# A change to a kernel

A Trainium2 kernel in Tile. Each change is traced through the code before it is run; then its result is given, and at the end why.

## The inputs

From the reference program:

~~~python
D_MODEL = 1024
BATCH = 1
SEQ = 512
DEPTH = 1
HEAD_DIM = 64
N_HEADS = D_MODEL // HEAD_DIM
NSA_HEADS = N_HEADS // 2
SWA_HEADS = N_HEADS - NSA_HEADS
NSA_KV = 2
NSA_GROUP = NSA_HEADS // NSA_KV
SWA_KV = 2
SWA_GROUP = SWA_HEADS // SWA_KV
MIX_WIDTH = (NSA_HEADS + SWA_HEADS) * HEAD_DIM
SWA_WINDOW = 128
NSA_WINDOW = 512
CMP_LEN = 32
CMP_STRIDE = 16
CMP_HIDDEN = 256
SLC_BLOCK = 64
SLC_TOPK = 16
NSA_BRANCHES = 3
BAND_QBLOCK = 128
SLC_QCHUNK = 64
D_FF = 2816
CONV_WIDTH = 3
ROPE_THETA = 10000.0
RMS_EPS = 1e-6
NEG = -1e30
BIG = 1e9
IN_SIZES = [
    NSA_HEADS * HEAD_DIM,
    NSA_KV * HEAD_DIM, NSA_KV * HEAD_DIM,
    NSA_KV * HEAD_DIM, NSA_KV * HEAD_DIM,
    NSA_KV * HEAD_DIM, NSA_KV * HEAD_DIM,
    NSA_HEADS * NSA_BRANCHES,
    SWA_HEADS * HEAD_DIM,
    SWA_KV * HEAD_DIM, SWA_KV * HEAD_DIM,
]
IN_WIDTH = int(sum(IN_SIZES))
IN_SPLITS = [int(v) for v in np.cumsum(IN_SIZES)[:-1]]
DEPTH_2 = 2
BLOCK_Q = 128
EPS = 1e-6
NEG_INF = -1e30
def setup_inputs(seed=0):
    out = dict(first_inputs(seed))
    for name, value in second_inputs(seed + 1).items():
        if name != "x":
            out[name + "_2"] = value
    return out
def setup_inputs(seed=0):
    import zlib
    import numpy as np
    out = dict(_drawn_inputs(seed))
    spreads = {}
    factors = {'swa_sinks': 6.745,
     'conv_b': 2.997,
     'l0_mla_q_a_norm_2': 8.0,
     'l0_mla_kv_a_norm_2': 2.849,
     'l0_mla_q_norm_2': 8.0,
     'l0_mla_k_norm_2': 8.0,
     'l1_fox_q_norm_2': 4.805,
     'l1_fox_k_norm_2': 5.897}
    for name, (base, spread) in spreads.items():
        noise = np.random.default_rng([zlib.crc32(name.encode()), seed]).standard_normal(out[name].shape)
        drawn = base * np.exp(spread * noise) if base else spread * noise
        out[name] = __import__('jax').numpy.asarray(drawn.astype(out[name].dtype))
    for name, factor in factors.items():
        out[name] = (out[name] * factor).astype(out[name].dtype)
    return out
~~~

## The kernel

This version passes the check below. Parts that the changes do not touch are left out, as marked.

~~~python
from contextlib import ExitStack
import numpy as np
import concourse.bass as bass
import concourse.tile as tile
from concourse import mybir
F32 = mybir.dt.float32
F32R = mybir.dt.float32r
I32 = mybir.dt.int32
AF = mybir.ActivationFunctionType
OP = mybir.AluOpType
AX = mybir.AxisListType
PSUM = bass.MemoryType.PSUM
S = 512
D = 1024
DFF = 2816
FT = DFF // 128
NT = S // 128
EPS = 1e-6
NEG = -1e30
CHUNK = 1024
# ... lines 21 to 25 left out
    qn, kc, vc, ks, vs, kw, vw, gn, qw, ksw, vsw = np.cumsum(
        [0, 512, 128, 128, 128, 128, 128, 128, 24, 512, 128])
# ... lines 28 to 96 left out
def pack(w, groups):
    out = []
    for cols, kc in groups:
        nk = w.shape[0] // 128
        a = np.asarray(w)[:, cols].reshape(nk, 128, len(cols))
        for k0 in range(0, nk, kc):
            out.append(np.ascontiguousarray(a[k0:k0 + kc].transpose(1, 0, 2)))
    return out
def stream(o, name, chunks):
    SHAPES[name] = [c.shape[1:] for c in chunks]
# ... lines 107 to 112 stand in the diff
W1A, W1B = ((0, .5), (.1, .5), (.3, .6)), ((0, .5), (.5, 1), (0, .3))
WAIT1H, WAIT1N, ACT_FROM1 = 4, 3, 2
LEAD2, SHARE2 = 45000, 13000
# ... lines 116 to 126 left out
def ff_groups():
    half = FT // 2
    at = [0, 2] + list(range(3, half + 1, 2))
    return [[[h * half + f for f in range(a, b)] for a, b in zip(at[:-1], at[1:])] for h in range(2)]
def pack_ffn(o, n, gate, up, down):
    r = np.arange(128)
    w = np.concatenate([gate, up], 1)
    half = DFF // 2
# ... lines 135 to 151 left out
def prepare(a):
# ... lines 153 to 159 left out
    w1 = one["cmp_w1"].reshape(2, 32, 64, 256)
# ... lines 161 to 172 left out
    for kind, n in PLAN1:
        if kind in kinds:
# ... lines 175 to 194 left out
    for kind, n in PLAN2:
# ... lines 196 to 238 left out
class Stream:
    def __init__(self, c, name, hi=("act",), lo=("dve",), first=0, ahead=False):
        self.c, self.ap, self.shapes, self.hi, self.lo, self.ahead = c, c.A[name], SHAPES[name], hi, lo, ahead
        self.at, self.n, self.ready, self.first, self.place = 0, 0, [], first, {}
    def fetch(self):
        with self.c.tc.high_priority(offset=self.first):
            self.split()
    def split(self):
# ... lines 247 to 251 left out
        raw = c.wp.tile([128, CHUNK], F32, name="wraw", tag="wraw", bufs=2)
        nc.sync.dma_start(raw[:, :e], src)
        if self.n in self.place:
            hi, lo = self.place[self.n]()
        else:
            hi = c.wp.tile([128, CHUNK], F32R, name="whi", tag="whi", bufs=2)
            lo = c.wp.tile([128, CHUNK], F32R, name="wlo", tag="wlo", bufs=2)
# ... lines 259 to 262 left out
        eng = nc.vector if self.lo[self.n % len(self.lo)] == "dve" else nc.gpsimd
# ... lines 264 to 266 left out
    def load(self, kk, cols, hold=False):
        if not self.ready:
            self.fetch()
        if self.ahead and not self.ready[1:] and not hold and self.n < len(self.shapes):
            self.fetch()
        shape, parts = self.ready.pop(0)
        assert shape == (kk, cols), (shape, kk, cols)
        return parts
class Core:
# ... lines 276 to 281 left out
        self.sp = pool("scratch")
    def t(self, i, shape=(128, S), dt=F32, bufs=2):
        return self.sp.tile(list(shape), dt, name=f"t{i}", tag=f"t{i}", bufs=bufs)
    def small(self, name, shape, dt=F32, bufs=2, pool=None):
        return (pool or self.sp).tile(list(shape), dt, name=name, tag="s_" + name, bufs=bufs)
# ... lines 287 to 289 left out
    def con(self, name):
        t, o, w = CON[name]
        return self.cons[t][:, o:o + w]
# ... lines 293 to 295 left out
    def mm(self, out, lhsT, rhs, start, stop, **k):
        self.nc.tensor.matmul(out, lhsT=lhsT, rhs=rhs, start=start, stop=stop, **k)
    def mm3(self, out, a, b, start, stop, **k):
        self.mm(out, a[0], b[0], start, False, **k)
        self.mm(out, a[1], b[0], False, False, **k)
        self.mm(out, a[0], b[1], False, stop, **k)
    def setup(self):
# ... lines 303 to 306 left out
        self.cons = {}
        nc.sync.dma_start(self.vecs, A["vecs"])
        self.bias = self.cp.tile([128, 2], F32, name="bias")
# ... lines 310 to 316 stand in the diff
        if not self.next:
            self.ahead(*a, **k)
        st, xs, fill = self.next
        self.next = None
        if not self.x:
            self.x = [self.xp.tile([128, S], F32, name=f"x{k}") for k in range(8)]
            for k in range(8):
                self.nc.sync.dma_start(self.x[k], self.A["xt"][k])
                if k in (0, 3):
                    st.fetch()
            self.load_con(self.cp, "con0")
            self.ident = self.con("ident")
        return st, xs, fill
    def manual(self, on):
        if on and not self.ordered:
            e = mybir.EngineType
            self.ordered = ExitStack()
            self.ordered.enter_context(self.tc.manual_schedule(engines={e.PE, e.DVE, e.Activation, e.Pool}))
        if not on and self.ordered:
            self.ordered.close()
            self.ordered = None
# ... lines 338 to 350 stand in the diff
    def square_acc(self, acc, src, first, eng="pool", s=ALL):
        nc = self.nc
        if first:
            nc.scalar.activation(acc[:, s], src[:, s], AF.Square)
            return
# ... lines 356 to 381 stand in the diff
        filled = set()
        def steps(ks, s):
            ks = [k for k in ks if (k, s.start) not in filled]
            filled.update((k, s.start) for k in ks)
            def step(i):
                if i < len(ks):
                    k = ks[i]
                    if xs[k] is None:
                        xs[k] = [self.xsp.tile([128, S], F32R, name="x" + n, tag="xs", bufs=16) for n in "hl"]
                    if self.pending:
                        self.pending(k, s)
# ... lines 393 to 407 left out
        def fill(ks, s):
            for _ in steps(ks, s):
                pass
        fill.steps = steps
        return xs, fill
    def squares(self):
        nc = self.nc
        self.pending = None
        acc = [self.sp.tile([128, S], F32, name="acc", tag="acc", bufs=1), self.t(0)]
# ... lines 417 to 419 left out
    def dense(self, st, outs, kc, xs, fill=None, split=0):
        n, nk = len(outs), len(xs)
        held = []
        for k0 in range(0, nk, kc):
            ks = range(k0, min(k0 + kc, nk))
            at = k0 // kc
# ... lines 426 to 430 left out
            if fill and at == 1 < split:
                fill([k for ks, _ in held for k in ks], HALVES[0])
            if at + 1 < split:
                continue
            for s in HALVES if len(held) > 1 else [ALL]:
                if fill:
                    fill([k for ks, _ in held for k in ks], s)
                for ks, (wh, wl) in held:
                    for k in ks:
                        x = [t[:, s] for t in xs[k]]
                        for o in range(n):
# ... lines 442 to 450 stand in the diff
        for k0 in range(0, nk, kc):
            kk = min(kc, nk - k0)
            wh, wl = st.load(kk, cols)
            if fill:
                fill(range(k0, k0 + kk), ALL)
            for k in range(kk):
                xh, xl = xs[k0 + k]
                for i in range(NT):
                    s = slice(128 * i, 128 * (i + 1))
                    a = k0 + k
                    first = a == 0 and (cols > 256 or i % 2 == 0)
                    self.mm(outs[i], xh[:, s], wh[:, k], first, False, skip_group_check=True)
# ... lines 463 to 471 stand in the diff
            bank = lambda: pp.tile([128, S], F32, name="mm", tag="mm", bufs=8)
            st, xs, fill = self.begin(gain, name, first=FIRST)
            if post:
                st.place[2] = st.place[len(st.shapes) - 1] = lambda: [
                    fp.tile([128, CHUNK], F32R, name="w" + n, tag="w" + n) for n in "hl"]
                self.norm_bank = bank
# ... lines 478 to 482 left out
            def activate(grp, ps):
                rb = got["rb"]
                for n, f in enumerate(grp):
# ... lines 486 to 500 left out
                    else:
# ... lines 502 to 504 left out
                        nc.vector.tensor_tensor(a, ps[2 * n + 1], rb, op=OP.mult)
                        nc.vector.tensor_tensor(a, a, gt, op=OP.mult)
                    hi = fp.tile([128, S], F32R, name="ah", tag="act", bufs=22)
                    lo = fp.tile([128, S], F32R, name="al", tag="act", bufs=22)
                    nc.scalar.copy(hi, a)
                    nc.vector.tensor_tensor(lo, a, hi.bitcast(F32), op=OP.subtract)
                    act.append((hi, lo))
            def first(grp, ps):
                self.manual(True)
                self.go(self.dense(st, ps, 2, xs, fill, 3 if post else 2))
# ... lines 515 to 524 stand in the diff
                    ps = [bank() for _ in range(2 * len(grp))]
                    if half == n == 0:
                        first(grp, ps)
                        continue
                    self.go(self.dense(st, ps, CHUNK // (128 * len(ps)), xs))
                    activate(grp, ps)
                if half == 1:
                    self.table(ACT_EXP, got["last"])
                elif conv:
                    self.ropecs = self.rope_table(self.cp)
                if half == 1 and post:
                    acc = self.sp.tile([128, S], F32, name="acc", tag="acc", bufs=1)
                def done(m, ps, s=ALL):
# ... lines 538 to 555 left out
    def down_last(self, st, ps, act, norm, y, acc):
        nc = self.nc
        nk = len(act)
        held = []
        out = [[ps[2 * h + n // 2][:, 256 * (n % 2):256 * (n % 2) + 256] for n in range(4)] for h in range(2)]
        def add(k, w, n, h):
# ... lines 562 to 564 left out
        for k0 in range(0, nk, 2):
# ... lines 566 to 569 left out
            for k in (k0, k0 + 1):
                for n in range(4):
                    for h in range(2):
                        add(k, w, n, h)
        def products(p, h):
            for n in (2 * p, 2 * p + 1):
                for k, w in held:
                    add(k, w, n, h)
        def done(p, h, stage):
            s = HALVES[h]
            for n in (2 * p, 2 * p + 1):
                if stage == 0:
                    nc.vector.tensor_tensor(y[4 + n][:, s], y[4 + n][:, s], out[h][n], op=OP.add)
                if stage == 1:
# ... lines 584 to 634 stand in the diff
            eng.tensor_tensor(self.x[k][:, s], self.x[k][:, s], y[k][:, s], op=OP.add)
        self.pending = add
        return half
# ... lines 638 to 641 left out
        self.pp = es.enter_context(self.tc.tile_pool(name=name + "ps", bufs=1, space=PSUM))
        return es
    BANKS = dict(mm=3, s=2, t=2, o=1)
    def bank(self, tag="mm"):
        return self.pp.tile([128, S], F32, name="ps_" + tag, tag=tag, bufs=self.BANKS[tag])
    def stacked(self, src, tag, bufs=2):
# ... lines 648 to 654 left out
    def doubled(self, src, tag, bufs=2):
        nc = self.nc
        k = self.ap.tile([128, 2, S], F32R, name=tag, tag=tag, bufs=bufs)
        lo = self.ap.tile([128, S], F32R, name=tag + "l", tag=tag + "l", bufs=min(bufs, 2))
# ... lines 659 to 668 left out
    def softmax(self, scores, spans, mask, scale, sink=None, mult=None, qscale=None):
# ... lines 670 to 673 left out
        at = 0
# ... lines 675 to 685 left out
    def weigh(self, p, m, spans, scale, sink, mult, qscale):
        nc = self.nc
        mx, neg, sm, tmp = (m[:, NT * j:NT * j + NT] for j in range(4))
# ... lines 689 to 694 left out
        at = 0
# ... lines 696 to 707 left out
        at = 0
# ... lines 709 to 715 left out
    def go(self, gen):
        while True:
            try:
                next(gen)
            except StopIteration as e:
                return e.value
# ... lines 722 to 738 left out
    def later(self, wait, step):
        self.due.append([wait, step])
# ... lines 741 to 765 left out
    PT_AT = {0: 0, 1: 512, 3: 896, 2: 1024}
# ... lines 767 to 805 left out
    def split_v(self, v, ps, n, rt=None):
        nc = self.nc
        hi, lo = v[:, :n, 0], v[:, :n, 1]
        ps = ps[:, :64 * n].rearrange("p (h d) -> p h d", d=64)
# ... lines 810 to 829 left out
    def add_x(self, m, ps, s=ALL):
# ... lines 831 to 843 left out
    def held_chunks(self, st, *at):
        for n in at:
            st.place[n % len(st.shapes)] = lambda: [t[:, :CHUNK] for t in self.new_pt()]
    def out_last(self, st, os, done):
        ps = [self.bank(t) for t in ("mm", "mm", "mm", "s", "s", "t", "t", "o")]
        held = [st.load(1, D) for _ in os]
# ... lines 850 to 865 left out
        nc.vector.tensor_tensor(a, ps, crb, op=OP.mult)
# ... lines 867 to 869 left out
    def blocks(self, src, ty):
# ... lines 871 to 885 left out
        for c in range(2):
            hi, lo = [self.yp.tile([128, S], F32R, name="z" + n, tag="y", bufs=8) for n in "hl"]
# ... lines 888 to 898 left out
    def hidden_t(self, hid):
        nc = self.nc
        pt = self.bank("t")
        for k in range(2):
            nc.tensor.transpose(pt[:, 64 * k:64 * k + 64], hid[:, 128 * k:128 * k + 128], self.ident[0:64, 0:64])
        h = [self.ap.tile([128, 2, 64], F32R, name="hid" + n, tag="hid" + n, bufs=2) for n in "hl"]
        src = pt[:, :128].rearrange("p (k c) -> p k c", k=2)
        nc.scalar.copy(h[0], src)
        nc.vector.tensor_tensor(h[1], src, h[0].bitcast(F32), op=OP.subtract)
        return h
# ... lines 909 to 916 stand in the diff
            val = lambda ty, kv: (lambda j: v[:, j, 2 * ty + kv].rearrange("p s d -> p (s d)"))
            got, os, done, y = {}, {}, [], [None] * 8
            g = self.small("g", [128, 4, NT, 24], bufs=1, pool=self.ap)
            gz, ge, gd, gate = (g[:, j] for j in range(4))
            def early(_):
# ... lines 922 to 929 stand in the diff
                nc.vector.tensor_tensor(vc, ps[1], rb, op=OP.mult)
                got["zk"] = self.blocks(self.rope_pair(ps[0], crb, srb), 0)
                got["zv"] = self.blocks(vc, 1)
            def values(_):
                ps = [self.bank(t) for t in "ttss"]
                rt = got["rt"]
                yield from self.dense_tok(st, [b[:, :408] for b in ps], 2, xs, 408)
                for i in range(NT):
                    self.split_v(v[:, i], ps[i], 6, rt[:, i:i + 1])
                    nc.vector.tensor_scalar(gz[:, i], ps[i][:, 384:408], rt[:, i:i + 1], None, op0=OP.mult)
# ... lines 940 to 1011 left out
            def banded_finish(n):
                p, a = divmod(n, 2)
                if a == 0:
                    os["b", p] = self.yp.tile([128, S], F32, name="o", tag="y", bufs=8)
                po = self.bank("o")
                for j in range(NT):
                    e = min(S, 128 * j + 256)
                    for s in range(2):
                        self.mm(po[:, 128 * j:e], val(2, a)(j), got["pt", n][s][:, 256 * j:256 * j + e - 128 * j],
                                s == 0 and j == 0, s == 1 and j == NT - 1, skip_group_check=True)
                    yield 2 * (e - 128 * j)
                self.fold(os["b", p], po, a)
                norm("b", p, a, "rs")
            def norm(kind, p, a, name):
                done.append(kind)
                if a == 0:
                    return
                if p == 0:
                    got["acc"] = self.sp.tile([128, S], F32, name="acc", tag="acc", bufs=1)
# ... lines 1031 to 1042 stand in the diff
                if a == br == 0:
                    got["e"] = yield from self.compressed_soft(q, p, got["kcr"], gate)
                h = p + 4 * a
                got["w", n] = yield from self.softmax(
                    lambda out, i, k0, k1: self.qk(out, q, k, a, i, k0, k1), self.CAUSAL, self.cmask, 0.125,
                    mult=gate[:, :, 3 * h + 1 + br])
            def gated_turn(n):
# ... lines 1050 to 1052 left out
                got["pt", n] = yield from self.causal_pt(got["w", n])
            def gated_finish(n):
                p, a, br = n // 4, n // 2 % 2, n % 2
                if br == 0:
                    if a == 0:
                        os["n", p] = self.yp.tile([128, S], F32, name="o", tag="y", bufs=8)
# ... lines 1059 to 1078 left out
            self.go(lane)
            o = [self.split_o(os["n", n], self.vec("o_norm", n), *(("q", 3) if n else ("k", 2))) for n in range(4)]
            acc = self.sp.tile([128, S], F32, name="acc", tag="acc", bufs=1)
            z = [None] * 8
            t = {}
            def second(m, ps, s=ALL, stages=(0, 1, 2)):
                if 0 in stages:
                    t[m] = self.t(m % 2)
                    nc.vector.tensor_tensor(t[m][:, s], ps, got["rs2"][:, s], op=OP.mult)
# ... lines 1088 to 1094 stand in the diff
                        nc.scalar.activation(acc, z[m], AF.Square)
                if 2 in stages and m:
                    (nc.gpsimd if s.start else nc.vector).tensor_tensor(acc[:, s], acc[:, s], self.sq[m % 2][:, s], op=OP.add)
            self.ahead("ffn_pre", "w1_ff", lo=["pool"] * 2 + ["dve"] * 98, first=FIRST)
            self.sq = {}
# ... lines 1100 to 1120 stand in the diff
            for n in range(2):
                c = slice(128 * n, 128 * n + 128)
                for k in range(4):
                    self.mm3(ps[p, h][:, 256 * n:256 * n + 256], (w[2 + p][0][:, k, c], w[2 + p][1][:, k, c]),
                             [t[:, HALVES[h]] for t in os[k]], k == n == 0, k == 3, skip_group_check=True)
# ... lines 1126 to 1132 stand in the diff
        mx = self.small("cm", [128, 2, NT, 2], bufs=2, pool=self.ap)
        cm = self.con("cmpm").rearrange("p (i c) -> p i c", i=NT)
        cv = self.con("cmpv").rearrange("p (i c) -> p i c", i=NT)
        for a in range(2):
            own = slice(64 * a, 64 * a + 64)
            ps = self.bank("s")
            for i in range(NT):
                s = slice(128 * i, 128 * i + 128)
                c = slice(32 * a, 32 * a + 32)
                out = ps[:, 32 * i:32 * i + 32]
                self.mm(out, q[:, a, s], kcr[:, 0, c], i == 0, False, skip_group_check=True)
# ... lines 1144 to 1150 left out
        nc.scalar.activation(e, e, AF.Exp, scale=0.125)
# ... lines 1152 to 1187 left out
        cs = pool.tile([128, S], F32, name="ropecs")
# ... lines 1189 to 1209 left out
    def rotate(self, t, cs):
        nc = self.nc
        a, b = slice(64, 96), slice(96, 128)
# ... lines 1213 to 1215 left out
        nc.vector.tensor_tensor(t[a], t[a], u[a], op=OP.add)
    def normed_latent(self, vs, gain):
        nc = self.nc
# ... lines 1219 to 1225 stand in the diff
            if len(vs) == 1:
                h = [self.yp.tile([128, S], F32R, name=gain + n, tag="y", bufs=8) for n in "hl"]
            else:
                h = [self.ap.tile([128, S], F32R, name=gain + n, tag=gain + n, bufs=len(vs)) for n in "hl"]
            nc.scalar.copy(h[0], v)
            nc.vector.tensor_tensor(h[1], v, h[0].bitcast(F32), op=OP.subtract)
            out.append(h)
        return out
    def mla_sb(self):
        nc, A = self.nc, self.A
        with self.pools("mla", ACT_FROM2):
            st, xs, fill = self.begin("l0_attn", "w2", lo=LO2, ahead=True)
# ... lines 1238 to 1245 left out
            nc.vector.tensor_scalar(far, self.ident, -NEG, None, op0=OP.mult)
            nc.vector.tensor_scalar(nones, self.con("ones")[:, 0:1], -1.0, None, op0=OP.mult)
            nc.vector.tensor_copy(hot8, self.con("hot8"))
            cs = self.ropecs
# ... lines 1250 to 1252 left out
            ps = [self.bank(t) for t in ("mm", "mm", "mm", "o")]
            self.manual(True)
            self.go(self.dense(st, ps, 2, xs, fill, 3))
# ... lines 1256 to 1268 stand in the diff
            cq = []
            for i in range(2):
                v = self.ap.tile([128, S], F32, name="cq", tag="kn", bufs=4)
                nc.vector.tensor_tensor(v, ps[i], rb, op=OP.mult)
                cq.append(v)
            ckv = self.ap.tile([128, S], F32, name="ckv", tag="kn", bufs=4)
            nc.vector.tensor_tensor(ckv, ps[2], rb, op=OP.mult)
            kr = self.ap.tile([128, S], F32, name="kr")
            nc.vector.tensor_tensor(kr[64:128], ps[3][64:128], rb[64:128], op=OP.mult)
# ... lines 1278 to 1283 left out
            os, qk, wt, pt, vm, kn, misc, done = {}, {}, {}, {}, {}, {}, {}, []
# ... lines 1285 to 1299 left out
            def stick_finish(h):
                p, a = divmod(h, 2)
                if a == 0:
                    os[4 + p] = self.yp.tile([128, S], F32, name="o", tag="y", bufs=8)
# ... lines 1304 to 1307 left out
            def latent_keys(_):
# ... lines 1309 to 1328 left out
                vv, r8, tmp = self.t(0)[0:8], self.t(1)[0:8], self.t(2)[0:8]
# ... lines 1330 to 1393 left out
            def finish(h):
                if h % 2 == 0:
                    os[h // 2] = self.yp.tile([128, S], F32, name="o", tag="y", bufs=8)
                po = self.bank("o")
                yield from self.causal_pv(po, pt["m", h], lambda j: vm[j, h // 4][:, h % 4].rearrange("p s d -> p (s d)"))
                self.fold(os[h // 2], po, h % 2)
                done.append(h)
# ... lines 1401 to 1431 left out
        sp = self.new_pt()
# ... lines 1433 to 1440 left out
        nc.scalar.activation(f, f, AF.Exp, scale=-1.0)
        nc.scalar.activation(f, f, AF.Ln, bias=1.0)
# ... lines 1443 to 1447 left out
        banks, z, sp, f, scores = soft
# ... lines 1449 to 1470 left out
    def fox(self):
        nc, A = self.nc, self.A
        with self.pools("fox", ACT_FROM3):
# ... lines 1474 to 1480 left out
            def norm():
                acc = self.squares()
                ps = self.bank("t")
                token["rt"] = self.rstd_tok(ps, acc, D)
                nc.vector.tensor_scalar(er, ps[:, :NT], EPS / D, EPS * EPS, op0=OP.mult, op1=OP.add)
# ... lines 1486 to 1500 left out
                nc.vector.scalar_tensor_tensor(z[:, i], ps[i][:, 320:336], token["rt"][:, i:i + 1],
                                               self.vec("fb", 0, 16), op0=OP.mult, op1=OP.add)
# ... lines 1503 to 1535 left out
            def project(n):
# ... lines 1537 to 1541 left out
                def first():
                    w = rms(sq)
                    def second():
                        normed(f, w)
                        qk[n] = self.doubled(f, "k", 2) if n % 2 else self.stacked(f, "q", 2)
                        return 3 * S
# ... lines 1548 to 1563 left out
            def finish(h):
                p, a = divmod(h, 2)
                if a == 0:
                    os[p] = self.yp.tile([128, S], F32, name="o", tag="y", bufs=8)
                po = self.bank("o")
                yield from self.causal_pv(po, pt[h], lambda j: v[:, j, h].rearrange("p s d -> p (s d)"))
                self.fold(os[p], po, a)
# ... lines 1571 to 1574 left out
    def run(self, stages):
        nc, tc = self.nc, self.tc
        self.setup()
        self.xsp = self.ctx.enter_context(tc.tile_pool(name="xs", bufs=1))
        self.yp = self.ctx.enter_context(tc.tile_pool(name="y", bufs=1))
# ... lines 1580 to 1585 left out
        if "2f" in stages:
            self.ffn("w2_ff", "l0_ffn")
        if "3a" in stages:
# ... lines 1589 to 1594 stand in the diff
            nc.sync.dma_start(self.A["out"][k], self.x[k])
STAGES = ("1a", "1f", "2a", "2f", "3a", "3f")
def program(tc, A, stages=STAGES):
    with ExitStack() as ctx:
        Core(ctx, tc, A).run(stages)
def kernel(**inputs):
    import concourse.bacc as _bacc
    import concourse.tile as _tile
    from concourse.bass_utils import run_bass_kernel_spmd as _run
# ... lines 1604 to 1612 left out
~~~

## The check

Each version is built for the chip and then run in the instruction-level simulator with its race detector on. The run must end, and the outputs must be finite and agree with the reference within bounds. A version can fail by a data race, a semaphore race, a deadlock, NaN or inf, wrong values, a read of memory that it has not written, or a refusal by the build. The simulator fills memory that was never written with NaN and refuses most reads of bytes that still belong to an earlier tile. Tile gives a tile its slot at its first write; tiles of one tag take their slots in the order in which the code first writes them, while other ready work may be reordered; a deadlock over slots is found when the kernel is built.

## Change 1, to the kernel above

~~~diff
--- before.py
+++ after.py
@@ -107,6 +107,9 @@
     o[name] = np.concatenate([c.reshape(-1) for c in chunks])
 SHAPES = {}
 ALL, HALVES = slice(0, S), (slice(0, S // 2), slice(S // 2, S))
+POOL1 = (1, 3)
+LO1 = "dddd" + "p" * 98
+LATE = 0
 LO2 = ["pool"] * 2 + ["dve"] * 2 + ["pool"] * 98
 FIRST = 100
 LEAD1, SHARE1A, SHARE1B = 86000, 12000, 4000
@@ -310,7 +313,8 @@
         nc.vector.memset(self.bias[:, 0:1], EPS)
         nc.vector.memset(self.bias[:, 1:2], float(np.pi / 2))
         self.eps = self.bias[:, 0:1]
-        self.ropecs = self.pending = self.next = self.hook = self.ordered = None
+        self.ropecs = self.pending = self.next = self.ordered = None
+        self.hooks = []
     def ahead(self, gain, name, **k):
         self.next = Stream(self, name, **k), *self.enter(gain)
     def begin(self, *a, **k):
@@ -338,13 +342,10 @@
     def table(self, name, after):
         with self.tc.issue_after(after.ins):
             self.nc.scalar.preload_act_table_set(name)
-    def newton(self, out, v, ln_in, scale, bias, tmp, step=None):
-        nc = self.nc
-        if step != 1:
-            nc.scalar.activation(tmp, ln_in, AF.Ln, scale=scale, bias=bias)
-            self.last_exp = nc.scalar.activation(out, tmp, AF.Exp, scale=-0.5)
-        if step == 0:
-            return
+    def newton(self, out, v, ln_in, scale, bias, tmp):
+        nc = self.nc
+        nc.scalar.activation(tmp, ln_in, AF.Ln, scale=scale, bias=bias)
+        self.last_exp = nc.scalar.activation(out, tmp, AF.Exp, scale=-0.5)
         nc.vector.tensor_tensor(tmp, out, out, op=OP.mult)
         nc.vector.scalar_tensor_tensor(tmp, tmp, -0.5, v, op0=OP.mult, op1=OP.mult)
         nc.vector.scalar_tensor_tensor(out, tmp, 1.5, out, op0=OP.add, op1=OP.mult)
@@ -356,26 +357,33 @@
         sq = self.t(3)
         nc.scalar.activation(sq[:, s], src[:, s], AF.Square)
         (nc.gpsimd if eng == "pool" else nc.vector).tensor_tensor(acc[:, s], acc[:, s], sq[:, s], op=OP.add)
-    def rstd(self, ps, acc, dim, name="rb", pool=None):
+    def rstd_tok(self, ps, acc, dim, s=ALL):
         nc = self.nc
         acc = acc if isinstance(acc, list) else [acc]
-        for i, a in enumerate(acc):
-            self.mm(ps, self.con("ones"), a, i == 0, i == len(acc) - 1)
-        v, tmp = self.t(1), self.t(2)
-        nc.vector.tensor_scalar(v, ps, 1.0 / dim, EPS, op0=OP.mult, op1=OP.add)
-        r = (pool or self.sp).tile([128, S], F32, name=name, tag=name, bufs=1) if name else self.t(3)
-        self.newton(r, v, ps, 1.0 / dim, self.eps, tmp)
-        return r
-    def rstd_tok(self, ps, acc, dim):
-        nc = self.nc
-        for i in range(NT):
-            for n, a in enumerate(acc):
-                self.mm(ps[:, i:i + 1], a[:, 128 * i:128 * i + 128], self.con("ones")[:, 0:1], i == n == 0,
-                        n == len(acc) - 1, skip_group_check=True)
-        r = self.small("rtok", [128, 3, NT])
-        nc.vector.tensor_scalar(r[:, 1], ps[:, :NT], 1.0 / dim, EPS, op0=OP.mult, op1=OP.add)
+        n = (s.stop - s.start) // 128
+        for i in range(n):
+            for m, a in enumerate(acc):
+                at = s.start + 128 * i
+                self.mm(ps[:, i:i + 1], a[:, at:at + 128], self.con("ones")[:, 0:1], i == m == 0,
+                        m == len(acc) - 1, skip_group_check=True)
+        r = self.small("rtok", [128, 3, NT])[:, :, :n]
+        nc.vector.tensor_scalar(r[:, 1], ps[:, :n], 1.0 / dim, EPS, op0=OP.mult, op1=OP.add)
         self.newton(r[:, 0], r[:, 1], r[:, 1], 1.0, 0.0, r[:, 2])
         return r[:, 0]
+    def spread(self, ps, r, out, s=ALL):
+        nc = self.nc
+        n = (s.stop - s.start) // 128
+        w = self.t(2).rearrange("p (i c) -> p i c", i=NT)[:, :n]
+        nc.vector.tensor_copy(w, r[:, :, None].to_broadcast([128, n, 128]))
+        yield
+        for i in range(n):
+            nc.tensor.transpose(ps[:, 128 * i:128 * i + 128], w[:, i], self.ident)
+        nc.scalar.copy(out[:, s], ps[:, :128 * n])
+    def rstd(self, ps, acc, dim, name="rb", pool=None):
+        r = self.rstd_tok(ps, acc, dim)
+        out = (pool or self.sp).tile([128, S], F32, name=name, tag=name, bufs=1) if name else self.t(3)
+        self.go(self.spread(ps, r, out))
+        return out, r
     def enter(self, gain):
         nc = self.nc
         xs = [None] * 8
@@ -442,9 +450,8 @@
                             w = (wh[:, k - ks[0], 128 * o:128 * (o + 1)], wl[:, k - ks[0], 128 * o:128 * (o + 1)])
                             self.mm3(outs[o][:, s], w, x, k == s.start == 0, k == nk - 1, skip_group_check=split > 0)
                             yield 3 * (s.stop - s.start)
-                    if self.hook:
-                        self.hook()
-                        self.hook = None
+                    if self.hooks:
+                        self.hooks.pop(0)()
             held = []
     def dense_tok(self, st, outs, kc, xs, cols, fill=None):
         nk = len(xs)
@@ -463,9 +470,8 @@
                     self.mm(outs[i], xh[:, s], wl[:, k], False, False, skip_group_check=True)
                     self.mm(outs[i], xl[:, s], wh[:, k], False, a == nk - 1, skip_group_check=True)
                     yield 3 * cols
-            if self.hook:
-                self.hook()
-                self.hook = None
+            if self.hooks:
+                self.hooks.pop(0)()
     def ffn(self, name, gain, conv=False, post=None):
         nc, tc = self.nc, self.tc
         with tc.tile_pool(name="ff", bufs=1) as fp, tc.tile_pool(name="ffps", bufs=1, space=PSUM) as pp:
@@ -515,10 +521,10 @@
                 acc = self.squares()
                 self.manual(False)
                 def scale():
-                    got["rb"] = self.rstd(bank(), acc, D)
+                    got["rb"], _ = self.rstd(bank(), acc, D)
                     self.table("gelu_apprx_tanh_and_others" if conv else "silu_and_others", self.last_exp)
                     activate(grp, ps)
-                self.hook = scale
+                self.hooks = [scale]
             for half, groups in enumerate(ff_groups()):
                 act = []
                 for n, grp in enumerate(groups):
@@ -584,51 +590,43 @@
                     self.square(n, y[4 + n], s)
                 if stage == 2:
                     (nc.gpsimd if h else nc.vector).tensor_tensor(acc[:, s], acc[:, s], self.sq[n][:, s], op=OP.add)
-        self.finish(products, done, norm)
+        self.finish(products, done, norm, LATE)
     def square(self, n, src, s):
         self.sq[n] = self.t(3)
         self.nc.scalar.activation(self.sq[n][:, s], src[:, s], AF.Square)
-    def finish(self, products, done, norm):
+    def finish(self, products, done, norm, late):
         st, _, fill = self.next
         self.sq = {}
         products(0, 0)
         products(1, 0)
-        st.fetch()
         for p in range(2):
             for stage in range(3):
                 done(p, 0, stage)
         products(0, 1)
-        norm(0, 0)
+        n0, n1 = norm(0), norm(1)
+        next(n0)
+        if not late:
+            st.fetch()
         products(1, 1)
+        next(n0, None)
         done(0, 1, 0)
-        norm(0, 1)
         filling = fill.steps(range(4), HALVES[0])
+        if late:
+            st.fetch()
         st.fetch()
         for work in ((1, 1, 0), (0, 1, 1), (0, 1, 2), (1, 1, 1), (1, 1, 2)):
             next(filling)
             done(*work)
         for _ in filling:
             pass
-        def hook():
-            norm(1, 0)
-            norm(1, 1)
-        self.hook = hook
+        self.hooks = [lambda: next(n1), lambda: next(n1, None)]
     def norm_later(self, bank, acc, y, gain):
         nc = self.nc
         r = self.sp.tile([128, S], F32, name="rb", tag="rb", bufs=1)
         self.norm_bank = bank
-        tmp = {}
-        def half(h, step):
-            s = HALVES[h]
-            if step == 0:
-                ps = self.norm_bank()[:, :S // 2]
-                self.mm(ps, self.con("ones"), acc[:, s], True, True)
-                v, t = tmp[h] = self.t(1)[:, s], self.t(2)[:, s]
-                nc.vector.tensor_scalar(v, ps, 1.0 / D, EPS, op0=OP.mult, op1=OP.add)
-                self.newton(r[:, s], v, ps, 1.0 / D, self.eps, t, 0)
-            else:
-                v, t = tmp[h]
-                self.newton(r[:, s], v, None, 1.0 / D, self.eps, t, 1)
+        def half(h):
+            ps, s = self.norm_bank(), HALVES[h]
+            yield from self.spread(ps, self.rstd_tok(ps, acc, D, s), r, s)
         def add(k, s):
             nc.vector.scalar_tensor_tensor(y[k][:, s], y[k][:, s], self.vec(gain, k), r[:, s], op0=OP.mult, op1=OP.mult)
             eng = nc.vector if k < 2 and s.start == 0 else nc.gpsimd
@@ -909,8 +907,7 @@
     def hybrid(self):
         nc, A = self.nc, self.A
         with self.pools("hyb", ACT_FROM1):
-            st, xs, fill = self.begin("attn_pre", "w1", lo=["dve"] * 4 + ["pool"] * 98, ahead=True)
-            self.held_chunks(st, -1)
+            st, xs, fill = self.begin("attn_pre", "w1", lo=[dict(d="dve", p="pool")[c] for c in LO1], ahead=True)
             self.load_con(self.ap, "con1")
             crb, srb = self.con("cos"), self.con("sin")
             v = self.ap.tile([128, NT, 6, 2, 64], F32R, name="v")
@@ -922,8 +919,7 @@
                 ps = [self.bank(), self.bank()]
                 yield from self.dense(st, ps, 4, xs, fill)
                 acc = self.squares()
-                rb = self.rstd(self.bank("t"), acc, D)
-                got["rt"] = self.rstd_tok(self.bank("t"), acc, D)
+                rb, got["rt"] = self.rstd(self.bank("t"), acc, D)
                 nc.vector.tensor_tensor(crb, crb, rb, op=OP.mult)
                 nc.vector.tensor_tensor(srb, srb, rb, op=OP.mult)
                 vc = self.t(3)
@@ -1031,12 +1027,12 @@
                 self.square_acc(got["acc"], os[kind, p], p == 0, "dve" if p == 3 else "pool")
                 if p == 3:
                     def rstd():
-                        got[name] = self.rstd(self.bank(), got["acc"], 512, name, self.ap)
+                        got[name], _ = self.rstd(self.bank("mm" if kind == "b" else "t"), got["acc"], 512, name, self.ap)
                         return 4 * S
                     if kind == "b":
                         self.later(WAIT1N, rstd)
                     else:
-                        self.hook = rstd
+                        rstd()
             def gated_soft(n):
                 p, a, br = n // 4, n // 2 % 2, n % 2
                 q, k = got["q%d" % p], got["kw" if br else "ks"]
@@ -1088,7 +1084,8 @@
                 if 1 in stages:
                     if z[m] is None:
                         z[m] = self.yp.tile([128, S], F32, name="ys", tag="y", bufs=8)
-                    nc.vector.tensor_tensor(z[m][:, s], y[m][:, s], t[m][:, s], op=OP.add)
+                    eng = nc.gpsimd if m in POOL1 else nc.vector
+                    eng.tensor_tensor(z[m][:, s], y[m][:, s], t[m][:, s], op=OP.add)
                     if m:
                         self.square(m % 2, z[m], s)
                     else:
@@ -1100,21 +1097,17 @@
             self.manual(True)
             self.out_tail(st, o, second, self.norm_later(self.bank, acc, z, "attn_post"))
     def out_tail(self, st, os, second, norm):
-        w = [st.load(4, 256)]
-        ps = []
+        w = [st.load(4, 256), st.load(4, 256, True)]
+        ps = [self.bank(t) for t in ("mm", "mm", "mm", "s")]
+        for k in range(4):
+            for m in range(4):
+                c = slice(128 * (m % 2), 128 * (m % 2) + 128)
+                self.mm3(ps[m], (w[m // 2][0][:, k, c], w[m // 2][1][:, k, c]), os[k], k == 0, k == 3)
+        w += [st.load(4, 256, True), st.load(4, 256, True)]
         for g in range(2):
-            ps.append([self.bank("mm"), self.bank("s" if g else "mm")])
-            for k, n in ([(k, n) for k in range(4) for n in range(2)] if g == 0
-                         else [(k, n) for n in range(2) for k in range(4)]):
-                c = slice(128 * n, 128 * n + 128)
-                self.mm3(ps[g][n], (w[g][0][:, k, c], w[g][1][:, k, c]), os[k], k == 0, k == 3)
-            if g == 0:
-                self.hook()
-                self.hook = None
-            w += [st.load(4, 256) for _ in range(2 - g)]
             for stage in range(3):
-                for n in range(2):
-                    second(2 * g + n, ps[g][n], ALL, (stage,))
+                for m in (2 * g, 2 * g + 1):
+                    second(m, ps[m], ALL, (stage,))
         ps = {}
         def products(p, h):
             ps[p, h] = self.bank("stto"[2 * h + p])
@@ -1126,7 +1119,7 @@
         def done(p, h, stage):
             for n in range(2):
                 second(4 + 2 * p + n, ps[p, h][:, 256 * n:256 * n + 256], HALVES[h], (stage,))
-        self.finish(products, done, norm)
+        self.finish(products, done, norm, LATE)
     def compressed_soft(self, q, p, kcr, gate):
         nc = self.nc
         e = self.ap.tile([128, NT, 2, 32], F32, name="e", tag="e", bufs=1)
@@ -1219,7 +1212,7 @@
         acc = self.sp.tile([128, S], F32, name="acc", tag="acc", bufs=1)
         for i, v in enumerate(vs):
             self.square_acc(acc, v, i == 0, "dve")
-        r = self.rstd(self.bank("t"), acc, 128 * len(vs), None)
+        r, _ = self.rstd(self.bank("t"), acc, 128 * len(vs), None)
         out = []
         for i, v in enumerate(vs):
             nc.vector.scalar_tensor_tensor(v, v, self.vec(gain, i), r, op0=OP.mult, op1=OP.mult)
@@ -1256,13 +1249,12 @@
             acc = self.squares()
             self.manual(False)
             pv = [self.bank("t"), self.bank("t")]
-            scale = {}
+            scale = []
             def norm():
-                scale["rb"] = self.rstd(self.bank("s"), acc, D)
-                scale["rt"] = self.rstd_tok(self.bank("s"), acc, D)
-            self.hook = norm
+                scale.extend(self.rstd(self.bank("s"), acc, D))
+            self.hooks = [norm]
             self.go(self.dense_tok(st, [b[:, c:c + 256] for b in pv for c in (0, 256)], 4, xs, 256))
-            rb, rt = scale["rb"], scale["rt"]
+            rb, rt = scale
             vs = self.ap.tile([128, NT, 8, 2, 64], F32R, name="v", tag="v", bufs=1)
             for i in range(NT):
                 self.split_v(vs[:, i], pv[i // 2][:, 256 * (i % 2):256 * (i % 2) + 256], 4, rt[:, i:i + 1])
@@ -1589,6 +1581,7 @@
             self.fox()
         if "3f" in stages:
             self.ffn("w3_ff", "l1_ffn")
+        self.manual(False)
         for k in range(8):
             if self.pending:
                 self.pending(k, ALL)
~~~

### Trace

1. The hunks, in order.
- New constants `POOL1`, `LO1`, `LATE = 0`.
- `self.hook` becomes the list `self.hooks`.
- `newton` loses `step`.
- `rstd_tok` takes a slice. New `spread` uses tag `t2` and transposes into the same PSUM bank. `rstd` is built from the two and returns a pair.
- `dense` and `dense_tok` pop one hook per chunk.
- `ffn`: `self.hooks = [scale]`.
- `finish`: a fetch moves, `norm` becomes a generator, two hooks are left behind.
- `norm_later.half` uses `rstd_tok` and `spread`.
- `hybrid`: `self.held_chunks(st, -1)` is removed (tags `whi`, `wlo`).
- `early` uses one bank "t". `norm` runs `rstd()` at once on bank "t".
- `second`: GpSimd add for m = 1, 3.
- `out_tail`: new load order, four banks, k outermost.
- `normed_latent`, `mla_sb`: unpacking of the pair. `run`: `manual(False)`.

2. `spread`, operands. `w` is `[128, n, 128]` fp32 in SBUF, written by a VectorE copy from the broadcast `r`. `r[p, i]` belongs to token 128i+p, so `w[p, i, c] = r[p, i]`, and the transpose gives `ps[c, 128i+p] = r[p, i]`, the layout of the old `rb`. Output dtype is fp32 as the input, and 4 × 128 = 512 columns fill one bank. The transposes overwrite columns 0..3 that `tensor_scalar` read; they depend on that read through `r` and `w`. `nc.scalar.copy(out[:, s], ps[:, :128 * n])` reads only written columns: 512 for ALL, 256 for a half.

3. `rstd_tok` on a half. For h = 1, `at` = 256, 384 and outputs are `ps[:, 0:1]`, `ps[:, 1:2]`. Only `i == m == 0` starts. The Trainium skill, page "PSUM — Partial Sum Buffer", states that the first flag clears the bits of the whole bank, so column 1 is overwritten on its first write and accumulated afterwards. Values are right. `rtok` has 2 slots; in `early` one tile now serves as `got["rt"]` and is last read in `values`.

4. Hooks from `finish`. The next `dense` has `split` 3 (`post`) or 3 (`mla_sb`), so three chunks are held. Half 0 runs `for ks, (wh, wl) in held` three times: the first pops `next(n1)`, the second pops `next(n1, None)`, the third finds the list empty. Then `fill(..., HALVES[1])` calls `add`, which reads `r[:, 256:512]`, written by the second hook. The order holds. For half 0, `next(n0, None)` precedes `fill.steps(range(4), HALVES[0])`.

5. GpSimd add. `z[m]`, `y[m]`, `t[m]` are SBUF tiles; `t[m]` comes from `self.t(m % 2)`. No PSUM operand reaches GpSimd. `got["rs2"]` is now set at trace time inside `norm`, before `out_tail` reads it.

6. Weight slots in `out_tail`. Call the four output chunks A, B, C, D; D is the last chunk of "w1". `whi` and `wlo` have `bufs=2`. With `ahead=True`, the earlier `load` has fetched A. `st.load(4, 256)` finds `ready = [A]`, fetches B and pops A. `st.load(4, 256, True)` pops B with no fetch. A and B fill both slots. All 16 `mm3` read them. The two held loads then fetch C and D; their writes wait for the release of A and B, whose readers are already in PE's order. No cycle here, and this is why placing D elsewhere looks unneeded.

7. Does the next stream fit while C and D are live? `products(p, h)` reads `w[2 + p]`. In `finish`:
- `products(0, 0)` reads C, `products(1, 0)` reads D.
- `products(0, 1)` is the last read of C.
- `st.fetch()` (since `LATE = 0`) makes chunk 0 of "w1_ff", the third live candidate; it takes C's slot, whose readers precede it.
- `products(1, 1)` is the last read of D.
- `st.fetch()` makes chunk 1 in D's slot, after that last read.
Under manual scheduling the split's engine instructions (hi on ScalarE, lo on GpSimd for chunks 0, 1) wait on PE. Does PE wait on anything behind them? `products(0, 1)` precedes the fetch and needs only C, `os` and bank "t". `products(1, 1)` needs bank "o", last used in the attention lane. `next(n0, None)` puts the ScalarE copy after chunk 0's split, which waits only on `products(0, 1)`. The old early fetch, which would have waited on `products(0, 1)` ahead of `done`, is gone, so the removal of `held_chunks` is matched.

8. PSUM banks in `out_tail` (mm 3, s 2, t 2, o 1). `ps` takes mm, mm, mm, s. `products` take s, t, t, o: `"stto"[0..3]`. The second "s" slot is free; both "t" slots were released after the `rs2` copy. `n0` takes "mm", which waits on `ps[0]`, last read in `second(0, ..., stage 0)`, traced earlier. `n1` runs inside the next `dense`, after `self.norm_bank = bank` in `ffn`. There `ps` holds 4 of 8 banks, so a fifth is free.

9. `down_last` in `ffn`. `ps` indices `2 * h + n // 2` give four banks; `n0` takes another of 8. Stream slots: `st.place[len(st.shapes) - 1]` keeps the last chunk outside `whi`. The fetch now comes later than before, after `products(0, 1)`. If `held` has a `whi` chunk, is it released? Before, two fetches needed two slots, the first issued before `products(0, 1)` under the same ordering, so at least one slot was free then; the second fetch stays after `products(1, 1)`. The lines forming `held` are left out.

10. Tag `t2`, 2 slots. `w` for `n0` is written at `next(n0)` and released after the transposes at `next(n0, None)`. Between them only the fetch and `products(1, 1)` are traced. For `n1`, only matmuls lie between the hooks. `t3` in `normed_latent`: `sq` tiles are released before `out` is written.

11. Bank "t" in the gated `norm`. `rstd()` allocates, uses and releases the bank with no yield. If both "t" slots were held by an interleaved generator whose readers come later, unordered scheduling still lets them run; `self.manual(True)` stands after the lane. Whether `ACT_FROM1` or the interleaver orders engines here is in left-out lines.

12. Precision. The fp32 transpose passes values uncast, and `newton` still refines `r` against `v`. `ln_in = r[:, 1]` with scale 1.0 and bias 0.0 is the form `rstd_tok` already had, with EPS added in `tensor_scalar`.

13. Weighing. No printed line shows a certain fault. The riskiest new access is the fetch of "w1_ff" chunk 0 into the slot of C with D still live; it is closed by `products(0, 1)` standing before `st.fetch()` and `products(1, 1)` before the second fetch. A slot deadlock in left-out lines (steps 9, 11) remains possible only. The forecast is a pass.

Verdict before the run: it passes the check (chance of passing: 66 in 100).

### Result

The version passed the check.

## Why change 1 passed

A near version deadlocked:

~~~text
DeadlockException: Deadlock detected!
Tile wraw_3273 (needed by I-3274, InstDMACopy from kernel.py::254) is waiting for a slot of tag 'wraw' (without tag= or offset=, a tile's tag is its name) of pool 'w' (bufs=2); all of that tag's slots are held by wraw_3111, wraw_3209.
Tile ps_mm_3024 (needed by I-3025, InstMatmult from kernel.py::298) is waiting for a slot of tag 'mm' of pool 'hybps' (bufs=3); all of that tag's slots are held by ps_mm_2972, ps_mm_2973, ps_mm_2974.
If the tiles on a line above must be live at the same time, raise bufs= for their tag or give some of them another tag.
  line 1608, in kernel: with _tile.TileContext(nc) as tc:
~~~

From that version to this one (the hunks that bear on the fault; 16 others are left out):

~~~diff
--- before.py
+++ after.py
@@ -1033,10 +1028,10 @@
                 if p == 3:
                     def rstd():
-                        got[name] = self.rstd(self.bank(), got["acc"], 512, name, self.ap)
+                        got[name], _ = self.rstd(self.bank("mm" if kind == "b" else "t"), got["acc"], 512, name, self.ap)
                         return 4 * S
                     if kind == "b":
                         self.later(WAIT1N, rstd)
                     else:
-                        self.hook = rstd
+                        rstd()
             def gated_soft(n):
                 p, a, br = n // 4, n // 2 % 2, n % 2
@@ -1109,6 +1104,5 @@
                 c = slice(128 * (m % 2), 128 * (m % 2) + 128)
                 self.mm3(ps[m], (w[m // 2][0][:, k, c], w[m // 2][1][:, k, c]), os[k], k == 0, k == 3)
-        self.hook()
-        self.hook = None
+        w += [st.load(4, 256, True), st.load(4, 256, True)]
         for g in range(2):
             for stage in range(3):
~~~

The tightest place was bank supply for the `rs2` norm in `out_tail`. Tag "mm" has 3 slots, and `ps = [self.bank(t) for t in ("mm", "mm", "mm", "s")]` takes all three.

In the near version `self.hook()` ran after those matmuls and called `self.rstd(self.bank(), ...)`, a fourth "mm" tile. The message names it: `ps_mm_3024` waits while `ps_mm_2972`, `ps_mm_2973` and `ps_mm_2974` hold the tag. Those three are released only after `second` runs `nc.vector.tensor_tensor(t[m][:, s], ps, got["rs2"][:, s], op=OP.mult)`, which needs the result of the waiting tile. The `wraw_3273` wait is likely a consequence. The cycle was found at build, so no program resulted.

This version calls `rstd()` inside `norm`, before `out_tail`, on `self.bank("mm" if kind == "b" else "t")`, so `rs2` needs no "mm" slot. The original kernel kept the hook safely because only two "mm" banks were live when `self.hook()` ran at `g == 0`.

The rule comes from the code's `BANKS` and the message: a slot is reused only after its holder's last reader, so that reader may not depend on the new tile.

On a chip. No chip run of this version is shown, and a pass in the simulator leaves that open.

The trace in hindsight. Steps 8 and 11 decided it: they counted mm, mm, mm, s and placed `rstd()` on bank "t", without naming the cycle this avoids. Step 13 ranked the weight fetch as riskiest instead. Step 8 is right in "`ps` holds 4 of 8 banks, so a fifth is free": it speaks of `ffn`, whose first group is `[0, 1]`, four banks. No step counts the banks for `n1` after `down_last`, where the next `dense` is in `mla_sb` with mm, mm, mm, o and no printed line there sets `self.norm_bank`. Steps 9 and 11 rested on left-out lines; the pass settles their slot doubts for the build.

To carry over. When a change raises the number of live banks of a PSUM tag to its `bufs`, check every hook or deferred step that allocates that tag before their release, and whether the releasing readers need its result.
